# A change to a kernel

A Trainium2 kernel in raw Bass. Each change is traced through the code before it is run; then its result is given, and at the end why.

## The inputs

From the reference program:

~~~python
D_MODEL = 1024
BATCH = 1
SEQ = 512
DEPTH = 1
GRID_W = 64
CTX_LEN = 256
MIX_WIDTH = D_MODEL
RWKV_WIDTH = MIX_WIDTH // 2
HEAD_SIZE = 64
RWKV_HEADS = RWKV_WIDTH // HEAD_SIZE
FNET_WIDTH = MIX_WIDTH - RWKV_WIDTH
FNET_GROUPS = 8
FNET_GROUP_W = FNET_WIDTH // FNET_GROUPS
DECAY_LORA = 64
ICLR_LORA = 64
GATE_LORA = 128
N_DIR = 2
SHIFT_WIDTH = 3 * RWKV_WIDTH + N_DIR * (DECAY_LORA + ICLR_LORA + GATE_LORA)
IN_WIDTH = SHIFT_WIDTH + FNET_WIDTH
N_EXPERTS = 32
TOP_K = 4
D_FF = D_MODEL
SWIGLU_LIMIT = 7.0
SWIGLU_ALPHA = 1.702
EXPERT_BLOCK = 128
DEEPNORM_ALPHA = (2.0 * DEPTH) ** 0.25
DEEPNORM_BETA = (8.0 * DEPTH) ** -0.25
LN_EPS = 1e-5
GN_EPS = 64e-5
DEPTH_2 = 2
HEAD_DIM = 64
Q_BLOCK = 128
ROPE_THETA = 10000.0
EPS = 1e-6
NSA_HEADS = 8
NSA_KV_GROUPS = 2
NSA_CMP_LEN = 32
NSA_CMP_STRIDE = 16
NSA_CMP_HIDDEN = 128
NSA_SEL_LEN = 64
NSA_SEL_TOPK = 16
NSA_WINDOW = 512
FORCE_SCORE = 1e9
NSA_WIDTH = NSA_HEADS * HEAD_DIM
NSA_KV_WIDTH = NSA_KV_GROUPS * HEAD_DIM
def setup_inputs(seed=0):
    out = dict(first_inputs(seed))
    for name, value in second_inputs(seed + 1).items():
        if name != "x":
            out[name + "_2"] = value
    return out
def setup_inputs(seed=0):
    import zlib
    import numpy as np
    out = dict(_drawn_inputs(seed))
    spreads = {}
    factors = {'c_ctx': 2.88,
     'b_ada': 3.591,
     'w2_decay': 8.0,
     'a0': 3.39,
     'a2_iclr': 3.948,
     'r_k': 7.457,
     'k_k': 5.135,
     'k_a': 5.708,
     'gn_g': 8.0,
     'gn_b': 8.0,
     'b_fno': 8.0,
     'b_router': 8.0,
     'b1': 8.0,
     'b2': 8.0,
     'norm_g_2': 3.075,
     'mem_norm_g_2': 8.0,
     'nsa_q_norm_2': 8.0,
     'nsa_k_norm_2': 8.0,
     'cmp_pe_k_2': 8.0,
     'cmp_pe_v_2': 4.24,
     'fox_q_norm_2': 8.0,
     'fox_k_norm_2': 8.0,
     'mem_q_norm_2': 8.0,
     'mem_k_norm_2': 8.0}
    for name, (base, spread) in spreads.items():
        noise = np.random.default_rng([zlib.crc32(name.encode()), seed]).standard_normal(out[name].shape)
        drawn = base * np.exp(spread * noise) if base else spread * noise
        out[name] = __import__('jax').numpy.asarray(drawn.astype(out[name].dtype))
    for name, factor in factors.items():
        out[name] = (out[name] * factor).astype(out[name].dtype)
    return out
~~~

## The kernel

This version passes the check below. Parts that the changes do not touch are left out, as marked.

~~~python
from contextlib import ExitStack, contextmanager
import numpy as np
import concourse.bass as bass
from concourse import mybir
F32 = mybir.dt.float32
F32R = mybir.dt.float32r
I32 = mybir.dt.int32
U32 = mybir.dt.uint32
ALU = mybir.AluOpType
ACT = mybir.ActivationFunctionType
AX_X = mybir.AxisListType.X
P = 128
D = 1024
KD = D // P
SEQ = 512
CTX = 256
TT = SEQ // P
# ... lines 18 to 22 left out
HS = 64
# ... lines 24 to 39 left out
MERGE0 = 4896
# ... lines 41 to 43 left out
SILU_PIECES = ((1304, 1816), (3360, 3872), (4384, 4896))
NCMP = 31
RING = 16
# ... lines 47 to 66 left out
    lane, step = p % CH, np.arange(CH)[None, :]
# ... lines 68 to 77 left out
        low = pair & ((lane // b) % 2 == 1) & ((step // b) % 2 == 0)
# ... lines 79 to 88 left out
    half = 32
# ... lines 90 to 105 left out
        at, where, parts = 0, {}, []
# ... lines 107 to 114 left out
class Chain:
    def __init__(self, eng, sem):
        self.eng, self.sem, self.n = eng, sem, 0
    def __call__(self, ins):
        ins.then_inc(self.sem, 1)
        self.n += 1
        self.eng.wait_ge(self.sem, self.n)
@contextmanager
def stage(nc, *names):
    with ExitStack() as keep:
        sems = [keep.enter_context(nc.semaphore(n)) for n in names]
        with nc.Block() as block:
            yield (block, *sems)
        for s in sems:
            nc.sync.sem_clear(s)
        nc.all_engine_barrier()
def bc(ap, axis, n):
    ap = ap.unsqueeze(axis)
    shape = list(ap.shape)
    shape[axis] = n
    return ap.to_broadcast(shape)
def turn(nc, bank, ident, groups):
    with stage(nc, "turned", "evac_v", "evac_a") as (block, turned, evac_v, evac_a):
        @block.tensor
        def _(pe):
            for g, (srcs, _) in enumerate(groups):
# ... lines 141 to 147 left out
                last.then_inc(turned, 1)
        def copies(eng, g):
            dst = groups[g][1]
            return dst, bank[g % 4][0:dst.shape[0], 0:dst.size() // dst.shape[0]]
        @block.vector
        def _(dve):
            for g in range(0, len(groups), 2):
                dve.wait_ge(turned, g + 1)
                dst, src = copies(dve, g)
                dve.tensor_copy(dst, src if dst.ndim == 2 else src.rearrange("p (a b) -> p a b", a=dst.shape[1])).then_inc(evac_v, 1)
        @block.scalar
        def _(act):
            for g in range(1, len(groups), 2):
# ... lines 161 to 186 stand in the diff
            src = bank[g % 4]
            return src if dst.ndim == 2 else src.rearrange("p (a b) -> p a b", a=dst.shape[1])
        @block.tensor
        def _(pe):
            for g, (srcs, _, _) in enumerate(groups):
                if g >= 4:
                    pe.wait_ge(lo_done, g - 3)
                for i, s in enumerate(srcs):
                    last = pe.transpose(bank[g % 4][:, i * P:(i + 1) * P], s, ident)
                last.then_inc(turned, 1)
        @block.scalar
        def _(act):
            for g, (_, hi, _) in enumerate(groups):
                act.wait_ge(turned, g + 1)
                act.activation(hi, shaped(g, hi), ACT.Copy).then_inc(hi_done, 1)
        @block.vector
        def _(dve):
            for g, (_, hi, lo) in enumerate(groups):
                dve.wait_ge(hi_done, g + 1)
                dve.tensor_tensor(lo, shaped(g, lo), hi.bitcast(F32), ALU.subtract).then_inc(lo_done, 1)
def front(nc, A, bank, T, ring, spill):
    S = T["s"]
    nb = len(ring)
    nq = 12
    both = 4
# ... lines 212 to 214 left out
        block, ada_in = sems[0], sems[1:1 + nb]
# ... lines 216 to 218 left out
        jobs = [(n, v) for n in range(nq) for v in ((0, 1) if n < both else (0,))]
# ... lines 220 to 222 left out
        def _(sp):
            sp.dma_start(T["c2"][:, 0:KD], A["c"][0].rearrange("(k p) -> p k", p=P)).then_inc(c_in, 16)
            sp.dma_start(T["c2"][:, KD:2 * KD], A["c_ctx"].rearrange("(k p) -> p k", p=P)).then_inc(c_in, 16)
            for n in range(nq):
                if n >= nb:
                    sp.wait_ge(prod, n - nb + 1)
                sp.dma_start(ring[n % nb][:, :, :], w[:, :, n * 512:(n + 1) * 512]).then_inc(ada_in[n % nb], 16)
# ... lines 230 to 284 left out
                dve.tensor_tensor(T["part"][:, n % 2, :], bank[n % 4][:, :], T["adab"][:, n * 512:(n + 1) * 512], ALU.add).then_inc(kept, 1)
# ... lines 286 to 328 left out
    loads = []
# ... lines 330 to 347 left out
        block, w_in = sems[0], sems[1:1 + nb]
        mu_in, mu_ready, lat, ctx, padded, kept, dve_step, padded_used, shift_done, squashed, w_hi, w_lo, wf_zeroed, tab_in, par_in = sems[1 + nb:]
# ... lines 350 to 465 left out
    S = T["s"]
# ... lines 467 to 487 left out
        def _(pool):
            pool.tensor_copy(W["w2"][:, :], T["w2"][:, bass.ts(c, P)]).then_inc(cur, 1)
            pool.tensor_copy(W["a2"][:, :], T["a2"][:, bass.ts(c, P)]).then_inc(cur, 1)
            pool.tensor_copy(par[:, :], T["par"][:, c, :]).then_inc(cur, 1)
            pool.tensor_copy(W["v"][:, :], T["mT"][:, c + 8, :]).then_inc(cur, 1)
            pool.wait_ge(cur, 4)
# ... lines 494 to 554 left out
            done(dve.tensor_scalar(W["kk"][:, :], k, par[:, 6:7], None, ALU.mult))
# ... lines 556 to 573 left out
            done(dve.tensor_tensor(W["kk"][:, :], W["kk"][:, :], W["t0"][:, :], ALU.mult))
# ... lines 575 to 581 left out
                done(dve.tensor_tensor(a, a, W["kk"][:, :], ALU.mult))
# ... lines 583 to 587 left out
                done(dve.scalar_tensor_tensor(out=ar[:, :, 0, :], in0=tiles(W["kk"][:, :]), scalar=-1.0,
                                              in1=tiles(W["e1"][:, d, :]), op0=ALU.mult, op1=ALU.mult))
# ... lines 590 to 593 left out
    S = T["s"]
# ... lines 595 to 621 left out
        def _(pool):
            eye = bc(S("eye2"), 1, 8)
            for g in range(nq):
                pool.tensor_copy(xt[g].rearrange("p (u s) -> p u s", u=8), eye).then_inc(eyes, 1)
                pool.tensor_copy(x[g].rearrange("p (u s) -> p u s", u=8), eye).then_inc(eyes, 1)
# ... lines 627 to 861 left out
    order = [[LATCH + i for i in range(NCH - LATCH)] + list(range(LATCH)),
             [NCH - 1 - i for i in range(NCH - LATCH)] + [LATCH - 1 - i for i in range(LATCH)]]
    first = NCH - LATCH
# ... lines 865 to 912 left out
    S = T["s"]
# ... lines 914 to 929 left out
        def _(act):
            act.wait_ge(var_in, 1)
            act.activation(W["var"][:, :], W["var"][:, :], ACT.Sqrt).then_inc(root, 1)
            act.wait_ge(turned, 1)
            act.activation(T["mixT"][:, c, :], ps[:, 2, :], ACT.Copy).then_inc(act_step, 1)
            act.wait_ge(act_step, 1)
# ... lines 936 to 965 left out
        def _(sp):
            sp.dma_start(Y["mem"][:, :, :], A["mem_2"][0].rearrange("(m p) d -> p m d", p=P)).then_inc(mem_in, 16)
            for l in range(LAYERS):
                sp.dma_start(Y["mg"][:, l, :], A["mem_norm_g_2"][l].rearrange("(k p) -> p k", p=P)).then_inc(mg_in, 16)
            sp.wait_ge(mt_out, 16)
            for l in range(LAYERS):
                sp.dma_start(memt[l], Y["memT"][:, l, :, :]).then_inc(memt_kept, 16)
            sp.wait_ge(memt_kept, 16 * LAYERS)
# ... lines 974 to 1034 left out
        def _(act):
            for i in range(2 * TT):
                act.wait_ge(chan, i + 1)
                act.activation(B["f12"][:, i % 2, i // 2, :], ps[:, i % 2, :], ACT.Copy).then_inc(chan_out, 1)
            act.wait_ge(mean_in, 1)
            act.activation(T["memrs"][:, :], T["memrs"][:, :], ACT.Sqrt).then_inc(root, 1)
            for j in range(4):
                act.wait_ge(pos, j + 1)
                act.activation(B["spec"][:, j, :], ps[:, 4 + j % 2, :], ACT.Copy).then_inc(pos_out, 1)
def mix_out(nc, A, ps, T, spill, H, K, N, kvrows):
    S = T["s"]
    with stage(nc, "w_in0", "w_in1", "w_in2", "w_in3", "x_in", "gate_in", "mod_in", "row_hi", "row_lo", "hi_done", "lo_done", "prod", "dve_step", "pool_step",
               "kv_in", "kv_mean", "kv_root") as sems:
        block, w_in, (x_in, gate_in, mod_in, row_hi, row_lo, hi_done, lo_done, prod, dve_step, pool_step, kv_in, kv_mean, kv_root) = sems[0], sems[1:5], sems[5:]
# ... lines 1049 to 1066 left out
        def _(pool):
            done = Chain(pool, pool_step)
            pool.wait_ge(mod_in, 64)
            done(pool.tensor_tensor(N["both"][:, :], N["bias"][:, :], N["scale"][:, :], ALU.mult))
            done(pool.tensor_tensor(N["shift"][:, :], N["shift"][:, :], N["both"][:, :], ALU.add))
            done(pool.tensor_tensor(N["scale"][:, :], N["scale"][:, :], N["gain"][:, :], ALU.mult))
# ... lines 1073 to 1089 left out
        def _(act):
            for j in range(4):
                act.activation(H["hi"][:, 2 * j:2 * j + 2, :], T["mixT"][:, 2 * j:2 * j + 2, :], ACT.Copy).then_inc(row_hi, 1)
            for q in range(4):
                act.wait_ge(w_in[q], 16)
                act.activation(K["hi"][q][:, :, :], K["raw"][q][:, :, :], ACT.Copy).then_inc(hi_done, 1)
            act.wait_ge(kv_mean, 1)
            act.activation(N["kr"][:, :], N["kr"][:, :], ACT.Sqrt).then_inc(kv_root, 1)
# ... lines 1098 to 1103 left out
                dve.tensor_tensor(H["lo"][:, at, :], T["mixT"][:, at, :], H["hi"][:, at, :].bitcast(F32), ALU.subtract).then_inc(row_lo, 1)
            for q in range(4):
                dve.wait_ge(hi_done, q + 1)
                dve.tensor_tensor(K["lo"][q][:, :, :], K["raw"][q][:, :, :], K["hi"][q][:, :, :].bitcast(F32), ALU.subtract).then_inc(lo_done, 1)
# ... lines 1108 to 1124 left out
                    done(dve.tensor_tensor(N["gated"][:, m % 2, :], ps[:, 4 * n + m, :], N["g1"][:, cut], ALU.mult))
                    done(dve.scalar_tensor_tensor(out=x[:, m, cut], in0=x[:, m, cut], scalar=ALPHA, in1=N["gated"][:, m % 2, :], op0=ALU.mult, op1=ALU.add))
                    done(dve.bn_stats(six[:, m, n, :], x[:, m, cut]))
def settle(nc, A, ps, T, R, M, N, spill, rows_in, raw_in, stored, kmt):
    S = T["s"]
# ... lines 1130 to 1280 left out
            done(dve.tensor_tensor(R["part"][:, :, :], R["eq"][:, :, :], bc(g4, 2, E), ALU.mult))
            dve.tensor_reduce(R["gates"][:, :, :], part_by, AX_X, ALU.add).then_inc(gated, 1)
# ... lines 1283 to 1290 left out
            done(dve.tensor_tensor_scan(R["first"][:, :], S("ones")[:, 0:E], R["nblk"][:, :], 0.0, ALU.mult, ALU.add))
            done(dve.tensor_tensor(R["first"][:, :], R["first"][:, :], R["nblk"][:, :], ALU.subtract))
            def chosen(dst, per_token_expert):
                done(dve.tensor_tensor(part, eq, per_token_expert, ALU.mult))
                done(dve.tensor_reduce(dst, R["part"][:, :, :], AX_X, ALU.add))
# ... lines 1296 to 1300 left out
            done(dve.tensor_reduce(R["low"][:, :], R["over"][:, 0:JK, :], AX_X, ALU.add))
            done(dve.tensor_tensor(R["blk"][:, :], R["blk"][:, :], R["low"][:, :], ALU.add))
            done(dve.scalar_tensor_tensor(out=R["low"][:, :], in0=R["low"][:, :], scalar=-64.0, in1=R["rank"][:, :], op0=ALU.mult, op1=ALU.add))
# ... lines 1304 to 1316 left out
    S = T["s"]
# ... lines 1318 to 1325 left out
        def counter(eng, name, first=0):
# ... lines 1327 to 1493 left out
def combine(nc, A, ps, T, x, G, spill, rows, rows_out):
    S = T["s"]
    with stage(nc, "x_in", "par_in", "b2_in", "weighed", "summed", "var_ready", "root_ready", "dve_step") as (
            block, x_in, par_in, b2_in, weighed, summed, var_ready, root_ready, dve_step):
        @block.sync
        def _(sp):
            sp.dma_start(G["b2"][:, :], A["b2"][0]).then_inc(b2_in, 16)
            sp.dma_start(G["gate"][:, :], spill[:, 7168:8192]).then_inc(par_in, 16)
            sp.dma_start(x[:, :, :], spill[:, 0:4096].rearrange("p (t d) -> p t d", t=TT)).then_inc(x_in, 16)
            sp.dma_start(G["gain"][:, :], A["ln2_g"][0].partition_broadcast(P)).then_inc(par_in, 16)
            sp.dma_start(G["bias"][:, :], A["ln2_b"][0].partition_broadcast(P)).then_inc(par_in, 16)
        @block.gpsimd
        def _(pool):
            for j in range(TT * TOPK):
                pool.indirect_dma_start(G["row"][:, j, :], None, rows_out, bass.IndirectOffsetOnAxis(ap=T["slot"][:, j:j + 1], axis=0)).then_inc(rows[j // TOPK], 16)
# ... lines 1509 to 1526 left out
        def _(act):
            for t in range(TT):
                act.wait_ge(var_ready, t + 1)
                act.activation(mv[:, t, 1:2], mv[:, t, 1:2], ACT.Sqrt).then_inc(root_ready, 1)
        @block.vector
        def _(dve):
            done = Chain(dve, dve_step)
            def add_rows(t):
# ... lines 1535 to 1538 left out
                dve.wait_ge(summed, t + 1)
# ... lines 1540 to 1545 left out
            def norm(t):
                dve.wait_ge(root_ready, t + 1)
                done(dve.reciprocal(mv[:, t, 1:2], mv[:, t, 1:2]))
                done(dve.tensor_scalar(x[:, t, :], x[:, t, :], mv[:, t, 0:1], mv[:, t, 1:2], ALU.subtract, ALU.mult))
                done(dve.tensor_tensor(x[:, t, :], x[:, t, :], G["gain"][:, :], ALU.mult))
                done(dve.tensor_tensor(x[:, t, :], x[:, t, :], G["bias"][:, :], ALU.add))
            for j in range(TT * TOPK):
                dve.tensor_scalar(G["weight"][:, j, :], S("ident"), T["g4"][:, j // TOPK, j % TOPK:j % TOPK + 1], None, ALU.mult).then_inc(weighed, 1)
            for t in range(TT):
                add_rows(t)
# ... lines 1556 to 1635 stand in the diff
    gains = [(L["qg"][:, :], A["nsa_q_norm_2"][l]), (L["kg"][:, :, :], A["nsa_k_norm_2"][l]), (L["fqg"][:, :], A["fox_q_norm_2"][l]),
             (L["fkg"][:, :], A["fox_k_norm_2"][l]), (L["mqg"][:, :], A["mem_q_norm_2"][l]), (L["fb"][:, :], A["fox_f_bias_2"][l])]
    nr, nh = len(raw), len(hi)
    step = raw[0].shape[1]
    parts = KD // step
    nrow = len(ROW_PIECES)
    pieces = list(ROW_PIECES) + [(p,) for p in SILU_PIECES]
    width = [sum(b - a for a, b in p) for p in pieces]
# ... lines 1644 to 1647 left out
    turned = [place[0].rearrange("p t (h s) -> p t h s", s=HS), place[1][:, :, 128:512].rearrange("p t (h s) -> p t h s", s=HS)]
    count = parts * len(pieces)
    landed = {q: 16 * sum(len(pieces[p // parts]) for p in range(q % nr, q + 1, nr)) for q in range(count)}
    with stage(nc, *[f"raw_in{i}" for i in range(nr)], "hi_done", "lo_done", "used", "prod", "prod_out", "sig", "silu_out", "mean_in", "root", "dve_step",
               "gain_in", "rest_in", "sums", "row_mean", "row_root", "h_ready", "h_turned", "row_hi", "row_lo") as sems:
        block, raw_in, rest = sems[0], sems[1:1 + nr], sems[1 + nr:]
        hi_done, lo_done, used, prod, prod_out, sig, silu_out, mean_in, root, dve_step = rest[:10]
# ... lines 1655 to 1844 left out
def head_norms(nc, jobs, sq, r, loads=()):
    with stage(nc, "mean_in", "root", "dve_step", "loaded") as (block, mean_in, root, dve_step, loaded):
        @block.sync
        def _(sp):
            for dst, src in loads:
                sp.dma_start(dst, src).then_inc(loaded, 16)
            if loads:
                sp.wait_ge(loaded, 16 * len(loads))
        at, spans = 0, []
        for src, dsts, gain, size in jobs:
# ... lines 1855 to 1878 left out
        def _(act):
            act.wait_ge(mean_in, 1)
            act.activation(r[0:jobs[0][0].shape[0], 0:at], r[0:jobs[0][0].shape[0], 0:at], ACT.Sqrt).then_inc(root, 1)
# ... lines 1882 to 1884 left out
        S = T["s"]
# ... lines 1886 to 1931 left out
    S = T["s"]
# ... lines 1933 to 1935 left out
        def _(sp):
            for dst, src in loads:
                sp.dma_start(dst, src).then_inc(loaded, 16)
            sp.wait_ge(loaded, 16 * len(loads))
# ... lines 1940 to 1977 left out
        def _(act):
            act.wait_ge(shifted, 1)
            act.activation(s3, s3, ACT.Exp).then_inc(expd, 1)
            act.wait_ge(pt, 1)
            act.activation(Z["cpT"][:, :, :], ps[:, 2:4, :], ACT.Copy).then_inc(pt_out, 1)
            act.wait_ge(pt_out, 1)
def attention(nc, ps, T, Z, units, outs, loads=()):
    S = T["s"]
# ... lines 1986 to 1989 left out
        def _(sp):
            for dst, src in loads:
                sp.dma_start(dst, src).then_inc(loaded, 16)
            if loads:
                sp.wait_ge(loaded, 16 * len(loads))
# ... lines 1995 to 2093 left out
                    dve.tensor_tensor(o["to"], o["from"], o["silu"], ALU.mult).then_inc(o_out, 1)
def forget_bias(nc, ps, T, Z, L):
    S = T["s"]
    with stage(nc, "eased", "sq", "logf", "cum", "blank", "cum_out", "low_out", "dve_step") as (
# ... lines 2098 to 2100 left out
        def _(dve):
# ... lines 2102 to 2108 left out
            dve.tensor_tensor(Z["lf"][:, 0, :, :], Z["lf"][:, 0, :, :], Z["lf"][:, 1, :, :], ALU.subtract).then_inc(logf, 1)
            dve.wait_ge(cum_out, 4)
            for at, sign in ((0, 0), (64, 0), (0, 1), (64, 1)):
                high = Z["cc"][0:8, sign, :].bitcast(F32)
                if sign == 0:
                    dve.tensor_tensor(Z["cc"][at + 32:at + 40, 0, :], ps[0:8, 0, :], high, ALU.subtract).then_inc(low_out, 1)
                else:
                    dve.scalar_tensor_tensor(out=Z["cc"][at + 32:at + 40, 1, :], in0=ps[0:8, 0, :], scalar=-1.0, in1=high,
                                             op0=ALU.mult, op1=ALU.subtract).then_inc(low_out, 1)
# ... lines 2118 to 2129 left out
        @block.tensor
        def _(pe):
            pe.wait_ge(logf, 1)
            for tt in range(TT):
                for t2 in range(tt + 1):
# ... lines 2135 to 2209 stand in the diff
                        act.wait_ge(gates, m + 1)
# ... lines 2211 to 2216 stand in the diff
            def low(q):
# ... lines 2218 to 2247 stand in the diff
        def _(sp):
            for dst, src in pairs:
                sp.dma_start(dst, src).then_inc(moved, 16)
            sp.wait_ge(moved, 16 * len(pairs))
def split_ring(s, sb, tag, place, step, n):
    raw = [place[:, step * i:step * i + step, :] for i in range(12 // step)]
# ... lines 2254 to 2263 stand in the diff
        for t0 in range(0, nt, 4):
            ts = range(t0, min(t0 + 4, nt))
            out.append(([src(t, c) for t in ts], dst[:, c, t0 * P:(t0 + len(ts)) * P]))
    return out
def program(nc, A, out):
    spill = nc.dram_tensor("kept_rows", (P, 8192), F32).ap()
    rows_in = nc.dram_tensor("expert_in", (SEQ, D), F32).ap()
# ... lines 2271 to 2274 left out
    with ExitStack() as top:
        def sb(ctx, name, shape, dt=F32):
            return ctx.enter_context(nc.sbuf_tensor(name, shape, dt))
        top.enter_context(nc.allow_non_contiguous_dma(reason="vectors of a few thousand elements, channel by partition"))
        psum = top.enter_context(nc.psum_tensor("ps", [P, 8, 512], F32))
        ps = psum[:, :, :]
        bank = [psum[:, i, :] for i in range(8)]
        T = {}
        T["small"] = sb(top, "small", [P, COMMON])
        def table(n):
            at, width = SMALL_AT[n]
# ... lines 2286 to 2289 left out
        rows = [top.enter_context(nc.semaphore(f"rows_back{i}")) for i in range(TT)]
        T["onerow"] = sb(top, "onerow", [1, P])
        T["memrs"] = sb(top, "memrs", [P, 2])
        ident = T["s"]("ident")
        N = {"stats": sb(top, "stats1", [P, 96]), "minus": sb(top, "minus1", [P, TT])}
        at = RING_AT + EARLY * 8192
        for n, shape in {"kvr": [P, 2 * LAYERS, 512], "x1": [P, TT, D], "hT": [P, KD, SEQ], "gain": [P, D], "bias": [P, D], "scale": [P, D], "shift": [P, D]}.items():
            N[n] = nc.alloc_sbuf_tensor_at("mid_" + n, shape, F32, offset=at)
            at += 4 * int(np.prod(shape[1:]))
        with ExitStack() as mix:
# ... lines 2300 to 2328 left out
                            T["part"] = sb(s, "part", [P, 2, 512])
# ... lines 2330 to 2399 left out
            with ExitStack() as s:
                H = {n: sb(s, "mix_" + n, [P, KD, SEQ], F32R) for n in ("hi", "lo")}
                raw_at = nc.sbuf_base
                K = {"raw": [sb(s, f"o_raw{i}", [P, 4, 512]) for i in range(4)],
                     "lo": [nc.alloc_sbuf_tensor_at(f"o_lo{i}", [P, 4, 512], F32R, offset=raw_at + 8192 * i) for i in range(4)],
                     "hi": [sb(s, f"o_hi{i}", [P, 4, 512], F32R) for i in range(4)]}
# ... lines 2406 to 2409 left out
        with ExitStack() as route:
# ... lines 2411 to 2413 left out
            with ExitStack() as moe:
                raw_in = [moe.enter_context(nc.semaphore(f"raw_in{i}")) for i in range(RING)]
                stored = moe.enter_context(nc.semaphore("rows_stored"))
                R = {"nblki": sb(moe, "nblki", [P, E], I32), "list": sb(moe, "list", [64, MAXB], U32)}
                M = {"raw": nc.alloc_sbuf_tensor_at("raw", [P, RING, 2, D], F32, offset=RING_AT), "b12": sb(moe, "ex_b12", [P, D], F32R),
# ... lines 2419 to 2445 left out
        with stage(nc, "copied") as (block, copied):
            @block.vector
            def _(dve):
                dve.tensor_copy(T["mask"][:, 0, :], ident).then_inc(copied, 1)
                dve.tensor_copy(T["mask"][:, 1, :], T["s"]("causal")).then_inc(copied, 1)
                dve.tensor_copy(T["headrow"][:, :], T["s"]("headrow")).then_inc(copied, 1)
                dve.wait_ge(copied, 3)
# ... lines 2453 to 2455 left out
        for sem in [gathered] + rows:
            nc.gpsimd.sem_clear(sem)
        nc.all_engine_barrier()
def layer(nc, A, ps, bank, T, x, l, sb, kvrows, kmt):
    S = T["s"]
    ident = S("ident")
    with ExitStack() as lay:
        L = {n: sb(lay, "ly_" + n, shape) for n, shape in {
            "qg": [P, HS], "kg": [P, 3, HS], "fqg": [P, HS], "fkg": [P, HS], "mqg": [P, P], "fb": [P, 8]}.items()}
        hh, hl = sb(lay, "hh", [P, KD, SEQ], F32R), sb(lay, "hl", [P, KD, SEQ], F32R)
        oT = sb(lay, "oT", [P, 12, SEQ])
        ss = sb(lay, "ss", [P, 4])
        r = sb(lay, "headr", [P, 100])
        with ExitStack() as zs:
# ... lines 2470 to 2475 stand in the diff
                X = {n: sb(s, "in_" + n, shape) for n, shape in {"h": [P, TT, D], "ng": [P, D], "tmp": [P, D]}.items()}
                zring = split_ring(s, sb, "z", oT, 2, 3)
                del zring[0][5:]
                sq = silu[:, 8:12, :].rearrange("p a b -> p (a b)")
                project_z(nc, A, l, ps, T, L, x, X, ss, Z, silu, oT[:, 10:12, :], sq, r, hh, hl, *zring)
# ... lines 2481 to 2484 left out
            groups = []
# ... lines 2486 to 2500 left out
            loads = []
            for i, name in enumerate("kv"):
                for g in range(2):
                    w1 = A[f"cmp_w1_{name}_2"][l].rearrange("(l d) h -> d l h", d=HS)
                    for part in range(2):
                        to = cw1b[:, 16 * part:16 * part + 16, :] if i else halves[part][:, :, :]
# ... lines 2507 to 2539 left out
            with ExitStack() as nsa:
# ... lines 2541 to 2556 left out
                units, outs = [], []
                gates = Z["gate"][:, :, :].rearrange("p t (g r b) -> p t r b g", g=2, b=3)
                for rr in range(4):
# ... lines 2560 to 2562 left out
                    for i in range(TT):
                        for kT, va, b in ((Z["ksT"], 0, 1), (Z["kwT"], 128, 2)):
                            n = (i + 1) * P
                            units.append({
                                "n": n, "gate": gates[:, i, rr, b, :], "out": rr, "joint": None,
                                "lanes": [{"q": Z["qT"][at, rr, i * P:n], "k": kT[at, 0:n], "extra": [masked(i)],
                                           "v": [zb[:, kb, va + g * HS:va + (g + 1) * HS] for kb in range(i + 1)],
                                           "o": ps[at, 6 + rr % 2, i * P:n], "start": False, "stop": i == TT - 1 and b == 2}
                                          for g, at in enumerate(lanes)]})
                for h in range(4):
                    outs.append(result(h, 8 + h))
                    for i in range(0, TT, 2):
# ... lines 2575 to 2595 stand in the diff
        "nsa_k_norm_2", "cmp_pe_k_2", "cmp_w1_k_2", "cmp_w2_k_2", "cmp_pe_v_2", "cmp_w1_v_2", "cmp_w2_v_2", "fox_q_norm_2",
        "fox_k_norm_2", "fox_f_bias_2", "mem_q_norm_2", "mem_k_norm_2", "w_mem_kv_2", "w_branch_a_2", "w_branch_b_2",
        "w_branch_m_2", "w_out_2"]
def kernel(**inputs):
# ... lines 2600 to 2612 left out
~~~

## The check

Each version is built for the chip and then run in the instruction-level simulator with its race detector on. The run must end, and the outputs must be finite and agree with the reference within bounds. A version can fail by a data race, a semaphore race, a deadlock, NaN or inf, wrong values, a read of memory that it has not written, or a refusal by the build. The simulator fills memory that was never written with NaN and refuses most reads of bytes that still belong to an earlier tile. The race detector takes semaphore waits and drains, with what follows from them, as order. Queue order serves between TensorE's matmuls and transposes, except in the row-tile case below; on another engine it does not order a compute instruction's write after an earlier compute instruction's read, whatever the distance. It also counts as data races, when nothing orders them, two engines on one PSUM bank and 32-partition quadrant, reads included; two matmuls from different row tiles of one tiling mode into one bank and quadrant; and two Pool instructions in which different Q7 cores both read or both write the same 16 partitions, the cores being counted from each operand's start partition. A wait on an engine's compute instruction covers its earlier compute instructions. Most reads of SBUF or PSUM bytes last written under another tensor's name are refused, padding included.

## Change 1, to the kernel above

~~~diff
--- before.py
+++ after.py
@@ -161,26 +161,6 @@
                 act.wait_ge(turned, g + 1)
                 dst, src = copies(act, g)
                 act.activation(dst, src if dst.ndim == 2 else src.rearrange("p (a b) -> p a b", a=dst.shape[1]), ACT.Copy).then_inc(evac_a, 1)
-def turn_split(nc, bank, ident, groups, hi, lo):
-    with stage(nc, "turned", "hi_done", "lo_done") as (block, turned, hi_done, lo_done):
-        @block.tensor
-        def _(pe):
-            for g, (srcs, _) in enumerate(groups):
-                if g >= 4:
-                    pe.wait_ge(lo_done, g - 3)
-                for i, s in enumerate(srcs):
-                    last = pe.transpose(bank[g % 4][:, i * P:(i + 1) * P], s, ident)
-                last.then_inc(turned, 1)
-        @block.scalar
-        def _(act):
-            for g in range(len(groups)):
-                act.wait_ge(turned, g + 1)
-                act.activation(hi[:, g, :], bank[g % 4][:, :], ACT.Copy).then_inc(hi_done, 1)
-        @block.vector
-        def _(dve):
-            for g in range(len(groups)):
-                dve.wait_ge(hi_done, g + 1)
-                dve.tensor_tensor(lo[:, g, :], bank[g % 4][:, :], hi[:, g, :].bitcast(F32), ALU.subtract).then_inc(lo_done, 1)
 def turn_apart(nc, bank, ident, groups):
     with stage(nc, "turned", "hi_done", "lo_done") as (block, turned, hi_done, lo_done):
         def shaped(g, dst):
@@ -1556,80 +1536,6 @@
                 if t > 0:
                     norm(t - 1)
             norm(TT - 1)
-def split_stage(nc, jobs):
-    with stage(nc, "hi_done", "lo_done") as (block, hi_done, lo_done):
-        @block.scalar
-        def _(act):
-            for src, hi, _ in jobs:
-                act.activation(hi, src, ACT.Copy).then_inc(hi_done, 1)
-        @block.vector
-        def _(dve):
-            for i, (src, hi, lo) in enumerate(jobs):
-                dve.wait_ge(hi_done, i + 1)
-                dve.tensor_tensor(lo, src, hi.bitcast(F32), ALU.subtract).then_inc(lo_done, 1)
-            dve.wait_ge(lo_done, len(jobs))
-def split_jobs(src, hi, lo, n, step=2):
-    return [(src[:, i:i + step, :], hi[:, i:i + step, :], lo[:, i:i + step, :]) for i in range(0, n, step)]
-def split_gemm(nc, ps, w_piece, width, pieces, rows, hi_lhs, lo_lhs, raw, hi, lo, evac):
-    nr, nh = len(raw), len(hi)
-    step = raw[0].shape[1]
-    parts = KD // step
-    count = parts * pieces
-    with stage(nc, *[f"raw_in{i}" for i in range(nr)], "hi_done", "lo_done", "used", "prod", "prod_out") as sems:
-        block, raw_in, (hi_done, lo_done, used, prod, prod_out) = sems[0], sems[1:1 + nr], sems[1 + nr:]
-        @block.sync
-        def _(sp):
-            for q in range(count):
-                n, part = q // parts, q % parts
-                if q >= nr:
-                    sp.wait_ge(lo_done, q - nr + 1)
-                sp.dma_start(raw[q % nr][:, :, 0:width(n)], w_piece(n)[:, step * part:step * part + step, :]).then_inc(raw_in[q % nr], 16)
-        @block.tensor
-        def _(pe):
-            for q in range(count):
-                n, part = q // parts, q % parts
-                pe.wait_ge(lo_done, q + 1)
-                for m in range(rows):
-                    o = ps[:, (n % 2) * 4 + m, 0:width(n)]
-                    if part == 0 and n >= 2:
-                        pe.wait_ge(prod_out, (n - 2) * rows + m + 1)
-                    for k in range(step):
-                        kk = step * part + k
-                        w_hi, w_lo = hi[q % nh][:, k, 0:width(n)], lo[q % nh][:, k, 0:width(n)]
-                        pe.matmul(o, hi_lhs(kk, m), w_hi, start=(kk == 0), stop=False)
-                        pe.matmul(o, hi_lhs(kk, m), w_lo, start=False, stop=False)
-                        last = pe.matmul(o, lo_lhs(kk, m), w_hi, start=False, stop=(kk == KD - 1))
-                    if part == parts - 1 and m < rows - 1:
-                        last.then_inc(prod, 1)
-                last.then_inc(used, 1)
-        @block.scalar
-        def _(act):
-            def high(q):
-                act.wait_ge(raw_in[q % nr], 16 * (q // nr + 1))
-                if q >= nh:
-                    act.wait_ge(used, q - nh + 1)
-                act.activation(hi[q % nh][:, :, 0:width(q // parts)], raw[q % nr][:, :, 0:width(q // parts)], ACT.Copy).then_inc(hi_done, 1)
-            for q in range(min(nh, count)):
-                high(q)
-            for q in range(count):
-                if q + nh < count:
-                    high(q + nh)
-                if q % parts == parts - 1:
-                    for m in range(rows):
-                        if m < rows - 1:
-                            act.wait_ge(prod, (q // parts) * (rows - 1) + m + 1)
-                        else:
-                            act.wait_ge(used, q + 1)
-                        n = q // parts
-                        evac(act, n, m, ps[:, (n % 2) * 4 + m, 0:width(n)]).then_inc(prod_out, 1)
-        @block.vector
-        def _(dve):
-            for q in range(count):
-                dve.wait_ge(hi_done, q + 1)
-                if q >= nh:
-                    dve.wait_ge(used, q - nh + 1)
-                cut = (slice(None), slice(None), slice(0, width(q // parts)))
-                dve.tensor_tensor(lo[q % nh][cut], raw[q % nr][cut], hi[q % nh][cut].bitcast(F32), ALU.subtract).then_inc(lo_done, 1)
 def project_z(nc, A, l, ps, T, L, x, X, ss, Z, silu, sg, sq, r, hi_t, lo_t, raw, hi, lo):
     S = T["s"]
     w = A["w_in_2"][l].rearrange("(k p) n -> p k n", p=P)
@@ -2135,75 +2041,129 @@
                     last = pe.matmul(ps[0:8, 0, tt * P:(tt + 1) * P], Z["lf"][:, 0, t2, :],
                                      S("ones") if t2 < tt else S("upto"), start=(t2 == 0), stop=(t2 == tt))
             last.then_inc(cum, 1)
-def merge(nc, A, ps, T, U, l, raw, hi, lo):
+def finish(nc, A, ps, T, U, l, x, oT, raw, hi, lo):
     nr, nh = len(raw), len(hi)
+    ahead = 2
     jobs = [(n, b) for n in range(2) for b in range(3)]
     names = ("w_branch_a_2", "w_branch_b_2", "w_branch_m_2")
     count = 3 * len(jobs)
-    loads = [2 if q % 3 == 2 and jobs[q // 3][1] == 0 else 1 for q in range(count)]
-    landed = {q: 16 * sum(loads[p] for p in range(q % nr, q + 1, nr)) for q in range(count)}
-    with stage(nc, *[f"raw_in{i}" for i in range(nr)], "hi_done", "lo_done", "used", "gates", "branch", "sg", "mul", "dve_step") as sems:
-        block, raw_in, (hi_done, lo_done, used, gates, branch, sg, mul, dve_step) = sems[0], sems[1:1 + nr], sems[1 + nr:]
+    every = count + 4
+    ORDER = (4, 6, 0, 2, 8, 10)
+    loads = [2 if q % 3 == 2 and q < count and jobs[q // 3][1] == 0 else 1 for q in range(every)]
+    landed = {q: 16 * sum(loads[p] for p in range(q % nr, q + 1, nr) if p >= ahead) for q in range(every)}
+    with stage(nc, *[f"raw_in{i}" for i in range(nr)], "hi_done", "lo_done", "used", "gates", "branch", "sg", "mul", "o_hi", "o_lo", "summed",
+               "u_turned", "u_hi", "u_lo", "out_used", "out_prod", "out_added", "dve_step") as sems:
+        block, raw_in, rest = sems[0], sems[1:1 + nr], sems[1 + nr:]
+        (hi_done, lo_done, used, gates, branch, sg, mul, o_hi, o_lo, summed, u_turned, u_hi, u_lo, out_used, out_prod, out_added, dve_step) = rest
         @block.sync
         def _(sp):
-            for q in range(count):
-                (n, b), part = jobs[q // 3], q % 3
+            for q in range(ahead, every):
                 if q >= nr:
                     sp.wait_ge(lo_done, q - nr + 1)
+                else:
+                    sp.wait_ge(o_lo, 2)
+                to = raw[q % nr]
+                if q >= count:
+                    n, part = (q - count) // 2, (q - count) % 2
+                    src = A["w_out_2"][l].rearrange("(k p) n -> p k n", p=P)[:, 4 * part:4 * part + 4, n * 512:(n + 1) * 512]
+                    sp.dma_start(to, src).then_inc(raw_in[q % nr], 16)
+                    continue
+                (n, b), part = jobs[q // 3], q % 3
                 if part < 2:
-                    a = MERGE0 + b * D + n * 512
-                    src = A["w_in_2"][l].rearrange("(k p) n -> p k n", p=P)[:, 4 * part:4 * part + 4, a:a + 512]
+                    src = merge_gate_piece(A, l, n, b, part)
                 elif b == 0:
                     for g in range(2):
                         half = A[names[0]][l].rearrange("(g r d) n -> g d r n", g=2, r=4)[g][:, :, n * 512:(n + 1) * 512]
-                        sp.dma_start(raw[q % nr][g * HS:(g + 1) * HS, :, :], half).then_inc(raw_in[q % nr], 16)
+                        sp.dma_start(to[g * HS:(g + 1) * HS, :, :], half).then_inc(raw_in[q % nr], 16)
                     continue
                 else:
                     src = A[names[b]][l].rearrange("(k p) n -> p k n", p=P)[:, :, n * 512:(n + 1) * 512]
-                sp.dma_start(raw[q % nr][:, :, :], src).then_inc(raw_in[q % nr], 16)
+                sp.dma_start(to, src).then_inc(raw_in[q % nr], 16)
         @block.tensor
         def _(pe):
+            def three(o, x_hi, x_lo, w_hi, w_lo, first, last):
+                pe.matmul(o, x_hi, w_hi, start=first, stop=False)
+                pe.matmul(o, x_hi, w_lo, start=False, stop=False)
+                return pe.matmul(o, x_lo, w_hi, start=False, stop=last)
+            def merged(q, tt):
+                (n, b), part = jobs[q // 3], q % 3
+                m = (q // 3) * TT + tt
+                if m >= TT and part == 0:
+                    pe.wait_ge(sg, m - TT + 1)
+                if m >= TT and part == 2:
+                    pe.wait_ge(mul, m - TT + 1)
+                if part < 2:
+                    o, xh, xl, base, last_k = ps[:, tt, :], U["hh"], U["hl"], 4 * part, 7
+                else:
+                    o, xh, xl, base, last_k = ps[:, 4 + tt, :], U["oh"], U["ol"], 4 * b, 4 * b + 3
+                for k in range(4):
+                    kk, at = base + k, slice(tt * P, (tt + 1) * P)
+                    mm = three(o, xh[:, kk, at], xl[:, kk, at], hi[q % nh][:, k, :], lo[q % nh][:, k, :], part != 1 and k == 0, kk == last_k)
+                if part == 1:
+                    mm.then_inc(gates, 1)
+                elif part == 2:
+                    mm.then_inc(branch, 1)
+                elif tt == TT - 1:
+                    mm.then_inc(used, 1)
+            def turn_columns(n):
+                for k in range(4):
+                    for tt in range(TT):
+                        at = (4 * n + k) * P
+                        mm = pe.transpose(ps[:, 4 * n + k, tt * P:(tt + 1) * P], U["u"][:, tt, at:at + P], T["s"]("ident"))
+                    mm.then_inc(u_turned, 1)
+            def out_piece(i):
+                n, part, q = i // 2, i % 2, count + i
+                pe.wait_ge(lo_done, q + 1)
+                order = [(k, m) for k in range(4) for m in range(TT)] if n == 0 else [(k, m) for m in range(TT) for k in range(4)]
+                for k, m in order:
+                    kk, at = 4 * part + k, slice(m * P, (m + 1) * P)
+                    pe.wait_ge(u_lo, kk + 1)
+                    mm = three(ps[:, 4 * n + m, :], U["oh"][:, kk, at], U["ol"][:, kk, at], hi[q % nh][:, k, :], lo[q % nh][:, k, :],
+                               kk == 0, kk == KD - 1)
+                    if kk == KD - 1 and (m < TT - 1):
+                        mm.then_inc(out_prod, 1)
+                mm.then_inc(out_used, 1)
             for q in range(count):
-                (n, b), part = jobs[q // 3], q % 3
                 pe.wait_ge(lo_done, q + 1)
+                if q % 3 == 2:
+                    pe.wait_ge(o_lo, 4 if jobs[q // 3][1] == 0 else 6)
                 for tt in range(TT):
-                    m = (q // 3) * TT + tt
-                    if m >= TT and part == 0:
-                        pe.wait_ge(sg, m - TT + 1)
-                    if m >= TT and part == 2:
-                        pe.wait_ge(mul, m - TT + 1)
-                    if part < 2:
-                        o, xh, xl, base, last_k = ps[:, tt, :], U["hh"], U["hl"], 4 * part, 7
-                    else:
-                        o, xh, xl, base, last_k = ps[:, 4 + tt, :], U["oh"], U["ol"], 4 * b, 4 * b + 3
-                    for k in range(4):
-                        kk, at = base + k, slice(tt * P, (tt + 1) * P)
-                        pe.matmul(o, xh[:, kk, at], hi[q % nh][:, k, :], start=(part != 1 and k == 0), stop=False)
-                        pe.matmul(o, xh[:, kk, at], lo[q % nh][:, k, :], start=False, stop=False)
-                        mm = pe.matmul(o, xl[:, kk, at], hi[q % nh][:, k, :], start=False, stop=(kk == last_k))
-                    if part == 1:
-                        mm.then_inc(gates, 1)
-                    elif part == 2:
-                        mm.then_inc(branch, 1)
-                    elif tt == TT - 1:
-                        mm.then_inc(used, 1)
+                    if q == count - 1 and tt == 2:
+                        pe.wait_ge(summed, TT)
+                        pe.wait_ge(sg, count // 3 * TT)
+                        turn_columns(0)
+                    merged(q, tt)
+            out_piece(0)
+            pe.wait_ge(summed, 2 * TT)
+            turn_columns(1)
+            out_piece(1)
+            out_piece(2)
+            out_piece(3)
         def wait_used(eng, q):
-            if q % 3 == 0:
+            if q >= count:
+                eng.wait_ge(out_used, q - count + 1)
+            elif q % 3 == 0:
                 eng.wait_ge(used, q // 3 + 1)
             else:
                 eng.wait_ge(gates if q % 3 == 1 else branch, (q // 3 + 1) * TT)
         @block.scalar
         def _(act):
             def high(q):
-                act.wait_ge(raw_in[q % nr], landed[q])
+                if q >= ahead:
+                    act.wait_ge(raw_in[q % nr], landed[q])
                 if q >= nh:
                     wait_used(act, q - nh)
-                act.activation(hi[q % nh][:, :, :], raw[q % nr][:, :, :], ACT.Copy).then_inc(hi_done, 1)
-            for q in range(nh):
-                high(q)
-            for q in range(count):
-                if q + nh < count:
-                    high(q + nh)
+                act.activation(hi[q % nh], raw[q % nr], ACT.Copy).then_inc(hi_done, 1)
+            def high_columns(n):
+                for k in range(4 * n, 4 * n + 4):
+                    act.wait_ge(u_turned, k + 1)
+                    act.activation(U["oh"][:, k, :], ps[:, k, :], ACT.Copy).then_inc(u_hi, 1)
+            high(0)
+            high(1)
+            for c in ORDER:
+                act.activation(U["oh"][:, c:c + 2, :], oT[:, c:c + 2, :], ACT.Copy).then_inc(o_hi, 1)
+            for q in range(count - 1):
+                high(q + nh)
                 if q % 3 == 1:
                     for tt in range(TT):
                         m = (q // 3) * TT + tt
@@ -2211,6 +2171,11 @@
                         if m >= TT:
                             act.wait_ge(mul, m - TT + 1)
                         act.activation(U["sg"][:, tt, :], ps[:, tt, :], ACT.Sigmoid).then_inc(sg, 1)
+            high_columns(0)
+            high(count + 1)
+            high_columns(1)
+            high(count + 2)
+            high(count + 3)
         @block.vector
         def _(dve):
             done = Chain(dve, dve_step)
@@ -2218,30 +2183,60 @@
                 dve.wait_ge(hi_done, q + 1)
                 if q >= nh:
                     wait_used(dve, q - nh)
-                dve.tensor_tensor(lo[q % nh][:, :, :], raw[q % nr][:, :, :], hi[q % nh][:, :, :].bitcast(F32), ALU.subtract).then_inc(lo_done, 1)
-            for q in range(nh):
-                low(q)
-            for q in range(count):
-                if q + nh < count:
-                    low(q + nh)
+                dve.tensor_tensor(lo[q % nh], raw[q % nr], hi[q % nh].bitcast(F32), ALU.subtract).then_inc(lo_done, 1)
+            def low_columns(n):
+                for k in range(4 * n, 4 * n + 4):
+                    dve.wait_ge(u_hi, k + 1)
+                    dve.tensor_tensor(U["ol"][:, k, :], ps[:, k, :], U["oh"][:, k, :].bitcast(F32), ALU.subtract).then_inc(u_lo, 1)
+            def gated(q, tt):
+                n, b = jobs[q // 3]
+                m = (q // 3) * TT + tt
+                dve.wait_ge(sg, m + 1)
+                dve.wait_ge(branch, m + 1)
+                u = U["u"][:, tt, n * 512:(n + 1) * 512]
+                if b == 0:
+                    dve.tensor_tensor(u, U["sg"][:, tt, :], ps[:, 4 + tt, :], ALU.mult).then_inc(mul, 1)
+                    return
+                dve.tensor_tensor(U["tmp"][:, :], U["sg"][:, tt, :], ps[:, 4 + tt, :], ALU.mult).then_inc(mul, 1)
+                dve.wait_ge(mul, m + 1)
+                if b == 1:
+                    done(dve.tensor_tensor(u, u, U["tmp"][:, :], ALU.add))
+                else:
+                    dve.tensor_tensor(u, u, U["tmp"][:, :], ALU.add).then_inc(summed, 1)
+                    dve.wait_ge(summed, n * TT + tt + 1)
+            def added(n):
+                for m in range(TT):
+                    if m < TT - 1:
+                        dve.wait_ge(out_prod, n * (TT - 1) + m + 1)
+                    else:
+                        dve.wait_ge(out_used, 2 * n + 2)
+                    to = x[:, m, n * 512:(n + 1) * 512]
+                    dve.tensor_tensor(to, to, ps[:, 4 * n + m, :], ALU.add).then_inc(out_added, 1)
+            low(0)
+            low(1)
+            for i, c in enumerate(ORDER):
+                dve.wait_ge(o_hi, i + 1)
+                dve.tensor_tensor(U["ol"][:, c:c + 2, :], oT[:, c:c + 2, :], U["oh"][:, c:c + 2, :].bitcast(F32), ALU.subtract).then_inc(o_lo, 1)
+            for q in range(count - 1):
+                low(q + nh)
                 if q % 3 == 2:
-                    n, b = jobs[q // 3]
                     for tt in range(TT):
-                        m = (q // 3) * TT + tt
-                        dve.wait_ge(sg, m + 1)
-                        dve.wait_ge(branch, m + 1)
-                        u = U["u"][:, tt, n * 512:(n + 1) * 512]
-                        if b == 0:
-                            dve.tensor_tensor(u, U["sg"][:, tt, :], ps[:, 4 + tt, :], ALU.mult).then_inc(mul, 1)
-                        else:
-                            dve.tensor_tensor(U["tmp"][:, :], U["sg"][:, tt, :], ps[:, 4 + tt, :], ALU.mult).then_inc(mul, 1)
-                            dve.wait_ge(mul, m + 1)
-                            done(dve.tensor_tensor(u, u, U["tmp"][:, :], ALU.add))
-def add_stage(nc, x, y):
-    with stage(nc, "dve_step") as (block, dve_step):
-        @block.vector
-        def _(dve):
-            Chain(dve, dve_step)(dve.tensor_tensor(x, x, y, ALU.add))
+                        gated(q, tt)
+            gated(count - 1, 0)
+            gated(count - 1, 1)
+            low_columns(0)
+            gated(count - 1, 2)
+            gated(count - 1, 3)
+            low(count + 1)
+            low_columns(1)
+            low(count + 2)
+            added(0)
+            low(count + 3)
+            added(1)
+            dve.wait_ge(out_added, 2 * TT)
+def merge_gate_piece(A, l, n, b, part):
+    a = MERGE0 + b * D + n * 512
+    return A["w_in_2"][l].rearrange("(k p) n -> p k n", p=P)[:, 4 * part:4 * part + 4, a:a + 512]
 def load_stage(nc, pairs):
     with stage(nc, "moved") as (block, moved):
         @block.sync
@@ -2254,10 +2249,6 @@
     hi = [sb(s, f"{tag}hi{i}", [P, step, 512], F32R) for i in range(n)]
     lo = [sb(s, f"{tag}lo{i}", [P, step, 512], F32R) for i in range(n)]
     return raw, hi, lo
-def copy_evac(dst):
-    def evac(act, n, m, psum):
-        return act.activation(dst(n, m), psum, ACT.Copy)
-    return evac
 def tiles4(dst, src, cols, nt):
     out = []
     for c in range(cols):
@@ -2470,6 +2461,7 @@
             zb = sb(zs, "zb", [P, TT, 800])
             silu = sb(zs, "silu", [P, 12, SEQ])
             Z = {"zb": zb, "gate": sb(zs, "gate", [P, TT, 24])}
+            early_at = nc.sbuf_base + 5120 * 4
             za = Z["za"] = sb(zs, "za", [P, TT, 2560])
             spare = za[:, :, :].rearrange("p t n -> p (t n)")
             with ExitStack() as s:
@@ -2575,21 +2567,21 @@
                         units.append({"n": 256, "gate": None, "out": 4 + h, "joint": ps[:, 6 + h % 2, i * P:(i + 2) * P],
                                       "lanes": [{"q": Z["mqT"][:, h, j * P:(j + 1) * P], "k": kmT[:, h, :], "extra": [],
                                                  "v": [vm[:, kb, h * P:(h + 1) * P] for kb in range(2)]} for j in (i, i + 1)]})
-                attention(nc, ps, T, Z, units, outs)
+                early = [nc.alloc_sbuf_tensor_at(f"u_raw{i}", [P, 4, 512], F32, offset=early_at + 8192 * i)[:, :, :] for i in range(2)]
+                attention(nc, ps, T, Z, units, outs, [(early[i], merge_gate_piece(A, l, 0, 0, i)) for i in range(2)])
         with ExitStack() as s:
-            U = {"hh": hh, "hl": hl, "u": sb(s, "uu", [P, TT, D]),
-                 "sg": sb(s, "usg", [P, TT, 512]), "tmp": sb(s, "utmp", [P, 512])}
-            for n in ("oh", "ol"):
-                U[n] = sb(s, "u_" + n, [P, 12, SEQ], F32R)
-            split_stage(nc, split_jobs(oT, U["oh"], U["ol"], 12))
-            ring = split_ring(s, sb, "u", oT, 4, 2)
-            merge(nc, A, ps, T, U, l, *ring)
-            turn_split(nc, bank, ident, tiles4(U["hh"], lambda t, c: U["u"][:, t, c * P:(c + 1) * P], KD, TT), U["hh"], U["hl"])
-            w = A["w_out_2"][l].rearrange("(k p) n -> p k n", p=P)
-            split_gemm(nc, ps, lambda n: w[:, :, n * 512:(n + 1) * 512], lambda n: 512, 2, TT,
-                      lambda k, m: U["hh"][:, k, m * P:(m + 1) * P], lambda k, m: U["hl"][:, k, m * P:(m + 1) * P], *ring,
-                      copy_evac(lambda n, m: U["u"][:, m, n * 512:(n + 1) * 512]))
-            add_stage(nc, x[:, :, :], U["u"][:, :, :])
+            U = {"hh": hh, "hl": hl}
+            for n, shape in {"oh": [P, 12, SEQ], "ol": [P, 12, SEQ]}.items():
+                U[n] = sb(s, "u_" + n, shape, F32R)
+            U["sg"] = sb(s, "usg", [P, TT, 512])
+            assert nc.sbuf_base <= early_at
+            at = early_at + 16384
+            for n, shape, dt in (("u", [P, TT, D], F32), ("tmp", [P, 512], F32), ("hi0", [P, 4, 512], F32R), ("hi1", [P, 4, 512], F32R),
+                                 ("lo0", [P, 4, 512], F32R), ("lo1", [P, 4, 512], F32R)):
+                U[n] = nc.alloc_sbuf_tensor_at("uu_" + n, shape, dt, offset=at)
+                at += 4 * int(np.prod(shape[1:]))
+            assert at <= 229344
+            finish(nc, A, ps, T, U, l, x, oT, early + [oT[:, 4:8, :]], [U["hi0"][:, :, :], U["hi1"][:, :, :]], [U["lo0"][:, :, :], U["lo1"][:, :, :]])
 _INS = ["x", "c", "ctx", "c_ctx", "ln0_g", "ln0_b", "w_ada", "b_ada", "w_in", "mu_shift", "w0", "w2_decay", "a0", "a2_iclr",
         "g2_gate", "r_k", "k_k", "k_a", "gn_g", "gn_b", "w_fno", "b_fno", "w_out", "ln1_g", "ln1_b", "w_router", "b_router",
         "w1", "b1", "w2", "b2", "ln2_g", "ln2_b", "mem_2", "norm_g_2", "mem_norm_g_2", "w_in_2", "nsa_q_norm_2",
~~~

### Trace

1. Hunks in order.
   - `turn_split`, `split_stage`, `split_jobs`, `split_gemm`, `add_stage` and `copy_evac` go.
   - `merge` becomes `finish`, with new semaphores `o_hi`, `o_lo`, `summed`, `u_turned`, `u_hi`, `u_lo`, `out_used`, `out_prod` and `out_added`. It uses all eight PSUM banks and writes `x`.
   - `merge_gate_piece` is factored out.
   - `layer` gains `early_at`, two early raw buffers filled inside `attention`, and fixed addresses for `u`, `tmp`, `hi*` and `lo*`.

2. Removed helpers. In the printed lines their callers are the block that is also removed. `turn_apart` stays. `tiles4` stays and loses a caller. Nothing printed still names a removed function.

3. Space. `zs` opens with `zb` (4·800·4 = 12800 B), `silu` (24576 B) and `gate` (384 B), then 20480 B into `za`, so `early_at` is base + 58240. The new block puts `oh` and `ol` (24576 B each) and `sg` (8192 B) from the same base: 57344 B. The assertion `nc.sbuf_base <= early_at` holds by 896 B. From `early_at` + 16384 come 16384 + 2048 + 32768 B, which end at `early_at` + 67584. The absolute base is not printed, so the 229344 assertion cannot be formed.

4. Do the early loads overwrite something that attention still reads? They occupy bytes 20480 to 36864 of each `za` row. The lines that say what `spare` holds then are left out, so this stays undecided. The visible sides close: `attention` waits `16 * len(loads)` on its sync queue, and `stage` ends with a barrier, so `high(0)` and `high(1)` need no `raw_in` wait.

5. Raw ring, nr = 3, `ahead` = 2. Piece 2 lands in `oT[:, 4:8, :]`. `sp.wait_ge(o_lo, 2)` comes after the ORDER entries 4 and 6, so both ScalarE and VectorE have read those columns. Piece 3 waits `lo_done` 1, which is `low(0)` on raw 0. Piece 21 waits `lo_done` 19, which is `low(18)`, on raw 0. `landed[2]` is 32 for two DMAs and `landed[5]` is 48. `landed[3]` is 16, since piece 0 is excluded by `p >= ahead`. The ring closes.

6. hi/lo slots, nh = 2. `high(18)` calls `wait_used(16)`, gates ≥ 24. `high(19)` needs branch ≥ 24. `high(20)` needs `out_used` ≥ 1 and `high(21)` needs 2. ScalarE issues `high` 2 to 18 in the loop and then 19, 20 and 21, and VectorE does the same with `low`. Each piece is split once.

7. Branch operands. b = 0 reads `oh` 0 to 3, and ORDER gives those as entries 3 and 4, so `o_lo` ≥ 4 suffices. b = 1 and b = 2 wait for 6. Later `high_columns` overwrites `oh` 0 to 7. It waits on `u_turned`, whose transposes follow q = 11 and q = 14 on TensorE, so the old reads are done.

8. Could the tail deadlock? At q = 17, tt = 2, TensorE waits `summed` ≥ 4 (set at q = 8) and `sg` ≥ 24 (ScalarE, q = 16, after `high(18)`). `high(18)` needs gates 24 from q = 16 and a DMA that needs `lo_done` 16. VectorE runs `gated(17, 0)` and `gated(17, 1)` on branch 21 and 22, both before the transposes, then `low_columns(0)`, then the last two `gated`. TensorE's `merged(17, 2)` needs only `mul` 19. Later, `turn_columns(1)` waits `summed` 8, which VectorE reaches without needing anything after it. `low(19)` follows, and `out_piece(1)` gets `lo_done` 20. No cycle appears.

9. First transposes into banks 0 to 3. `sg` ≥ 24 covers all sigmoid reads of these banks. Their source, columns 0 to 511 of `u`, is complete at `summed` 4. In `turn_columns(1)`, banks 4 to 7 were read by all `gated` calls before `summed` 8. Both closed.

10. Question: when does `out_piece(0)` overwrite the transposed banks? `turn_columns(0)` leaves column block k in bank k: `ps[:, 4 * n + k, ...]`. ScalarE reads it by `act.activation(U["oh"][:, k, :], ps[:, k, :], ACT.Copy).then_inc(u_hi, 1)`, and VectorE reads it by `dve.tensor_tensor(U["ol"][:, k, :], ps[:, k, :], ...).then_inc(u_lo, 1)`. Hence `u_lo` = j says that banks 0 to j−1 have been read by both.
    `out_piece(0)` has n = 0, so `order` is k outer, m inner: (0,0), (0,1), (0,2), (0,3), (1,0) and so on. Its output is `ps[:, 4 * n + m, :]`, bank m, and its wait is `pe.wait_ge(u_lo, kk + 1)`.
    - (0,0): waits `u_lo` ≥ 1, writes bank 0. Safe.
    - (0,1): waits `u_lo` ≥ 1 again, writes bank 1 with `start=True`. Bank 1's reads are ordered only by `u_lo` ≥ 2.
    - (0,2) and (0,3): the same wait of 1, writing banks 2 and 3, which need 3 and 4.

11. Does another wait close that? The entry wait `lo_done` ≥ 19 is `low(18)`, which VectorE issues before `low_columns(0)`. The `merged(17, 2)` and `merged(17, 3)` between have `mul` ≥ 19 and 20, from q = 14, also earlier. `summed` ≥ 8, which would follow `low_columns(0)` on VectorE, is waited only after `out_piece(0)`. The 24 matmuls in between take time but are no ordering. So the write to bank 1 is unordered with ScalarE's and VectorE's reads of bank 1. The Trainium skill's PSUM page says a TensorE write beside another engine's read of one bank and quadrant collides, and asks for semaphores by bank.

12. The remaining pieces. `out_piece(1)` reuses banks 0 to 3 after `u_lo` 4. `out_piece(2)` and `out_piece(3)` use banks 4 to 7 after `out_piece(1)` has waited `u_lo` 8. `added(0)` counts `out_prod` 1 to 3 and `out_used` 2; `added(1)` counts 4 to 6 and `out_used` 4. These agree.

13. Weighing. The lack of order between (0,1) to (0,3) of `out_piece(0)` and the reads of banks 1 to 3 does not depend on the schedule, and between these engines the detector takes only waits and drains, with what follows from them, as order. In simulated time the reads may well end before the matmuls, so values may be right, but the pair stays unordered. The unseen use of `spare` is a lesser doubt. The forecast is a data race on PSUM banks 1 to 3 in `finish`.

Verdict before the run: it fails with a data race (chance of passing: 8 in 100).

### Result

The version failed with a data race.

~~~text
PsumBankConflict: PSUM bank conflict (core 0): PE WRITE(ps) and the earlier DVE READ(ps) both use PSUM bank 1, partitions 0-31, and nothing orders them: the earlier instruction is DVE instruction #1917 and engine PE is only synchronized with DVE instructions through #1916.
Prior Instruction I-13557 : DVE TensorTensor wait:S[u_hi]>=2 out=[dt.float32r@u_ol_set+512:[[6144, 128], [1, 512]]] in=[dt.float32@ps_set+512:[[4096, 128], [1, 512]], dt.float32@u_oh_set+512:[[6144, 128], [1, 512]]] op=AluOpType.subtract  update:S[u_lo]++1
Current Instruction I-12952 :  PE Matmult wait:S[u_lo]>=1 out=[dt.float32@ps_set+512:[[4096, 128], [1, 512]]] in=[dt.float32r@uu_hi0_11875_set:[[2048, 128], [1, 512]], dt.float32r@u_oh_set+128:[[6144, 128], [1, 128]]] start_tensor_calc=True stop_tensor_calc=False tile_size=(128, 128) tile_position=(0, 0) 
~~~

## Trying a fix

Steps 10 and 11 found this fault. DVE #1917 is the bank 1 subtract of `low_columns(0)`; the PE matmul, (k, m) = (0, 1) of `out_piece(0)`, waits only for `u_lo` ≥ 1, hence #1916. A repair must cover the output bank's readers besides column block `kk`.

~~~diff
--- before.py
+++ after.py
@@ -2118,5 +2118,5 @@
                 for k, m in order:
                     kk, at = 4 * part + k, slice(m * P, (m + 1) * P)
-                    pe.wait_ge(u_lo, kk + 1)
+                    pe.wait_ge(u_lo, max(kk, m) + 1)
                     mm = three(ps[:, 4 * n + m, :], U["oh"][:, kk, at], U["ol"][:, kk, at], hi[q % nh][:, k, :], lo[q % nh][:, k, :],
                                kk == 0, kk == KD - 1)
~~~

The first four matmul groups of `out_piece(0)` now wait for `u_lo` 1, 2, 3 and 4, so both readers of each bank are done before its overwrite. No cycle arises: the four `low_columns(0)` steps need only transposes issued before `out_piece(0)`. Later pieces keep or already exceed their waits, and no count or address changes. The remaining risk is a fault hidden so far, above all in the left-out use of `spare` under the early loads. Chance of passing: 86 in 100.

The patched version passed the check.

The run confirms that the patch closes the fault within the check; the patched version was not run on a chip. It cures the order: each first write to banks 0 to 3 waits for that bank's own `u_lo` count, and later groups already stand behind 4. It adds no needless wait there, because (0,1), (0,2) and (0,3) give up only the unordered overlap. The code shows no second place to mend.

## Why change 1 failed

The rule that decides the case is one PSUM bank and quadrant for one engine at a time, reads included. It stands in the check and in the Trainium skill's PSUM page. Before the change, `turn_split` and `split_gemm` were separate stages, with `all_engine_barrier` between them.

A chip is at risk too: a collision there raises an error and spoils reads, and a matmul landing first replaces the transposed block.

The trace in hindsight. The forecast was right. Step 10 decided it by setting the wait for (0,1) against what bank 1 needs, and step 11 ruled out the other waits.

The message confirms bank 1 and the VectorE read. The ScalarE read and banks 2 and 3, which the trace also named, follow from the same printed wait but were not reported. Step 13's remark that the reads may well end first was not tested.

Steps 3 and 4 left two doubts that rest on left-out lines: the absolute base and the contents of `spare`. The patched version keeps the allocations and the early loads, so both doubts are settled within the check. Its pass also supports the closures in steps 5 to 9 and 12.

To carry over. When separate stages are fused and matmuls write PSUM banks that other engines still evacuate, check each wait against the output bank index as well as the operand index, especially where the inner loop runs over banks.
